# Rescheduling the per-block RWKV preparation steps (lengths, units, bonus, gate, triangle) around the projection matmuls

A Trainium2 kernel in Tile, reviewed for correctness before it was run.

## The reference

~~~python
import math
import jax, jax.numpy as jnp
from jax import lax
import numpy as np
D_MODEL = 1024
BATCH = 1
SEQ = 512
DEPTH = 1
DEC_BATCH = 8
DEC_SEQ = 4
PAST_LEN = 512
PAGE_SIZE = 128
R_HEADS = 8
R_HEAD_DIM = 64
R_WIDTH = R_HEADS * R_HEAD_DIM
DECAY_LORA = 64
AAA_LORA = 64
GATE_LORA = 128
R_COLS = 3 * R_WIDTH + DECAY_LORA + AAA_LORA + GATE_LORA
A_HEADS = 4
A_QK_DIM = 64
A_V_DIM = 2 * A_QK_DIM
A_WIDTH = A_HEADS * A_V_DIM
A_COLS = A_HEADS * (2 * 2 * A_QK_DIM + A_V_DIM)
MIX_WIDTH = R_WIDTH + A_WIDTH
PROJ_COLS = A_COLS + R_COLS
D_FF = 2816
NUM_BUCKETS = 32
MAX_DISTANCE = 128
Q_BLOCK = 128
NORM_EPS = 1e-6
SUBLN_EPS = 1e-5
GN_EPS = 64e-5
N_SUBNORMS = 6
NEG_INF = -1e30
kernel_name = 'hybrid_rwkv7_diffattn_macaron_step'
def rms_norm(x, g, eps):
    xf = x.astype(jnp.float32)
    y = xf * lax.rsqrt(jnp.mean(xf * xf, axis=-1, keepdims=True) + eps)
    return (y * g.astype(jnp.float32)).astype(x.dtype)
def swiglu(x, w_in, w_out):
    gate, up = jnp.split(x @ w_in, 2, axis=-1)
    return (jax.nn.silu(gate) * up) @ w_out
def rel_bias(q_pos, k_pos, table):
    n = jnp.maximum(q_pos[:, None] - k_pos[None, :], 0)
    max_exact = NUM_BUCKETS // 2
    large = max_exact + (jnp.log(jnp.maximum(n, 1).astype(jnp.float32) / max_exact)
                         / math.log(MAX_DISTANCE / max_exact)
                         * (NUM_BUCKETS - max_exact)).astype(jnp.int32)
    large = jnp.minimum(large, NUM_BUCKETS - 1)
    bucket = jnp.where(n < max_exact, n, large)
    return jnp.transpose(table[bucket], (2, 0, 1)).astype(jnp.float32)
def diff_attend(q, k, v, q_pos, k_pos, table, lam):
    bias = rel_bias(q_pos, k_pos, table)
    s = jnp.einsum('bqhmd,bkhmd->bhmqk', q, k).astype(jnp.float32) * (A_QK_DIM ** -0.5)
    s = s + bias[None, :, None]
    s = jnp.where(k_pos[None, :] <= q_pos[:, None], s, NEG_INF)
    p = jax.nn.softmax(s, axis=-1)
    p = p[:, :, 0] - lam * p[:, :, 1]
    return jnp.einsum('bhqk,bkhd->bqhd', p.astype(v.dtype), v)
def diff_attend_blocked(q, k, v, table, lam):
    B, T = q.shape[0], q.shape[1]
    nb = T // Q_BLOCK
    qb = jnp.moveaxis(q.reshape(B, nb, Q_BLOCK, A_HEADS, 2, A_QK_DIM), 1, 0)
    k_pos = jnp.arange(T)
    starts = jnp.arange(nb) * Q_BLOCK
    def one(args):
        q_blk, s0 = args
        return diff_attend(q_blk, k, v, s0 + jnp.arange(Q_BLOCK), k_pos, table, lam)
    out = lax.map(one, (qb, starts))
    return jnp.moveaxis(out, 0, 1).reshape(B, T, A_HEADS, A_V_DIM)
def gather_pages(pool, page_table):
    g = pool[page_table]
    return g.reshape((page_table.shape[0], page_table.shape[1] * pool.shape[1]) + pool.shape[2:])
def wkv_scan(r, w, k, v, kk, a, s0):
    def step(S, inp):
        r_t, w_t, k_t, v_t, kk_t, a_t = inp
        sa = jnp.einsum('bhvk,bhk->bhv', S, -kk_t)
        S = (S * w_t[:, :, None, :] + sa[..., None] * (kk_t * a_t)[:, :, None, :]
             + v_t[..., None] * k_t[:, :, None, :])
        return S, jnp.einsum('bhvk,bhk->bhv', S, r_t)
    xs = tuple(jnp.moveaxis(t, 1, 0) for t in (r, w, k, v, kk, a))
    S, ys = lax.scan(step, s0.astype(jnp.float32), xs)
    return jnp.moveaxis(ys, 0, 1), S
def mixer(h, l, shift0, wkv0, attend, P):
    f32 = jnp.float32
    B, T = h.shape[0], h.shape[1]
    p = h @ P['w_in'][l]
    QK = A_HEADS * 2 * A_QK_DIM
    q = p[..., :QK].reshape(B, T, A_HEADS, 2, A_QK_DIM)
    k = p[..., QK:2 * QK].reshape(B, T, A_HEADS, 2, A_QK_DIM)
    v = p[..., 2 * QK:A_COLS].reshape(B, T, A_HEADS, A_V_DIM)
    lam_init = 0.8 - 0.6 * math.exp(-0.3 * l)
    lam = (jnp.exp(jnp.sum(P['da_lq1'][l].astype(f32) * P['da_lk1'][l].astype(f32)))
           - jnp.exp(jnp.sum(P['da_lq2'][l].astype(f32) * P['da_lk2'][l].astype(f32)))
           + lam_init)
    o = attend(q, k, v, lam)
    o_attn = (rms_norm(o, P['da_subln'][l], SUBLN_EPS) * (1.0 - lam_init)).reshape(B, T, A_WIDTH)
    pr = p[..., A_COLS:]
    prev = jnp.concatenate([shift0[:, None, :].astype(pr.dtype), pr[:, :-1]], axis=1)
    xr = pr + (prev - pr) * P['rw_mu'][l]
    r, kr, vr, w_lo, a_lo, g_lo = jnp.split(
        xr, [R_WIDTH, 2 * R_WIDTH, 3 * R_WIDTH, 3 * R_WIDTH + DECAY_LORA,
             3 * R_WIDTH + DECAY_LORA + AAA_LORA], axis=-1)
    log_w = -jax.nn.softplus(-(P['rw_w0'][l] + jnp.tanh(w_lo) @ P['rw_w2'][l])) - 0.5
    decay = jnp.exp(-jnp.exp(log_w.astype(f32)))
    a = jax.nn.sigmoid(P['rw_a0'][l] + a_lo @ P['rw_a2'][l])
    g = jax.nn.sigmoid(g_lo) @ P['rw_g2'][l]
    def heads(t):
        return t.reshape(B, T, R_HEADS, R_HEAD_DIM).astype(f32)
    kk = heads(kr * P['rw_kk'][l])
    kk = kk / jnp.maximum(jnp.sqrt(jnp.sum(kk * kk, axis=-1, keepdims=True)), 1e-12)
    kr = kr * (1.0 + (a - 1.0) * P['rw_ka'][l])
    rh, kh, vh, ah = heads(r), heads(kr), heads(vr), heads(a)
    y, wkv_new = wkv_scan(rh, heads(decay), kh, vh, kk, ah, wkv0)
    mu = jnp.mean(y, axis=-1, keepdims=True)
    var = jnp.mean(jnp.square(y - mu), axis=-1, keepdims=True)
    yn = ((y - mu) * lax.rsqrt(var + GN_EPS)).reshape(B, T, R_WIDTH)
    yn = yn * P['rw_gn_w'][l].astype(f32) + P['rw_gn_b'][l].astype(f32)
    bonus = jnp.sum(rh * kh * P['rw_rk'][l].astype(f32), axis=-1, keepdims=True) * vh
    o_rwkv = ((yn + bonus.reshape(B, T, R_WIDTH)) * g.astype(f32)).astype(h.dtype)
    out = jnp.concatenate([o_rwkv, o_attn.astype(h.dtype)], axis=-1) @ P['w_out'][l]
    return out, k, v, wkv_new, pr[:, -1]
def layer(x, l, shift0, wkv0, attend, P):
    g = P['norm_gains'][l]
    h = x + 0.5 * rms_norm(swiglu(rms_norm(x, g[0], NORM_EPS), P['ff1_in'][l], P['ff1_out'][l]), g[1], NORM_EPS)
    m, k, v, wkv, shift = mixer(rms_norm(h, g[2], NORM_EPS), l, shift0, wkv0, attend, P)
    h = h + rms_norm(m, g[3], NORM_EPS)
    h = h + 0.5 * rms_norm(swiglu(rms_norm(h, g[4], NORM_EPS), P['ff2_in'][l], P['ff2_out'][l]), g[5], NORM_EPS)
    return h, k, v, wkv, shift
def setup_inputs(seed: int = 0) -> dict:
    key = jax.random.key(seed)
    ks = iter(jax.random.split(key, 40))
    n_pages = PAST_LEN // PAGE_SIZE
    used = DEC_BATCH * n_pages
    n_pool = used + max(1, used // 4)
    def nrm(shape, scale):
        return jax.random.normal(next(ks), shape, jnp.float32) * scale
    inp = {}
    inp['x_prompt'] = nrm((BATCH, SEQ, D_MODEL), 1.0)
    inp['x_sample'] = nrm((DEC_BATCH, DEC_SEQ, D_MODEL), 1.0)
    inp['cache_k'] = nrm((DEPTH, n_pool, PAGE_SIZE, A_HEADS, 2, A_QK_DIM), 1.0)
    inp['cache_v'] = nrm((DEPTH, n_pool, PAGE_SIZE, A_HEADS, A_V_DIM), 1.0)
    inp['page_table'] = jax.random.permutation(next(ks), n_pool)[:used].reshape(DEC_BATCH, n_pages).astype(jnp.int32)
    inp['state_wkv'] = nrm((DEPTH, DEC_BATCH, R_HEADS, R_HEAD_DIM, R_HEAD_DIM), 0.3)
    inp['state_shift'] = nrm((DEPTH, DEC_BATCH, R_COLS), 1.0)
    inp['norm_gains'] = 1.0 + nrm((DEPTH, N_SUBNORMS, D_MODEL), 0.05)
    inp['ff1_in'] = nrm((DEPTH, D_MODEL, 2 * D_FF), D_MODEL ** -0.5)
    inp['ff1_out'] = nrm((DEPTH, D_FF, D_MODEL), D_FF ** -0.5)
    inp['ff2_in'] = nrm((DEPTH, D_MODEL, 2 * D_FF), D_MODEL ** -0.5)
    inp['ff2_out'] = nrm((DEPTH, D_FF, D_MODEL), D_FF ** -0.5)
    inp['w_in'] = nrm((DEPTH, D_MODEL, PROJ_COLS), D_MODEL ** -0.5)
    inp['w_out'] = nrm((DEPTH, MIX_WIDTH, D_MODEL), MIX_WIDTH ** -0.5)
    inp['rel_bias_table'] = nrm((NUM_BUCKETS, A_HEADS), 0.3)
    inp['da_lq1'] = nrm((DEPTH, A_QK_DIM), 0.1)
    inp['da_lk1'] = nrm((DEPTH, A_QK_DIM), 0.1)
    inp['da_lq2'] = nrm((DEPTH, A_QK_DIM), 0.1)
    inp['da_lk2'] = nrm((DEPTH, A_QK_DIM), 0.1)
    inp['da_subln'] = 1.0 + nrm((DEPTH, A_V_DIM), 0.05)
    inp['rw_mu'] = jax.random.uniform(next(ks), (DEPTH, R_COLS), jnp.float32)
    inp['rw_w0'] = nrm((DEPTH, R_WIDTH), 0.5) - 0.5
    inp['rw_w2'] = nrm((DEPTH, DECAY_LORA, R_WIDTH), 0.5 * DECAY_LORA ** -0.5)
    inp['rw_a0'] = nrm((DEPTH, R_WIDTH), 0.1)
    inp['rw_a2'] = nrm((DEPTH, AAA_LORA, R_WIDTH), 0.5 * AAA_LORA ** -0.5)
    inp['rw_g2'] = nrm((DEPTH, GATE_LORA, R_WIDTH), GATE_LORA ** -0.5)
    inp['rw_kk'] = 0.85 + nrm((DEPTH, R_WIDTH), 0.05)
    inp['rw_ka'] = 1.0 + nrm((DEPTH, R_WIDTH), 0.05)
    inp['rw_rk'] = nrm((DEPTH, R_HEADS, R_HEAD_DIM), 0.1)
    inp['rw_gn_w'] = 1.0 + nrm((DEPTH, R_WIDTH), 0.05)
    inp['rw_gn_b'] = nrm((DEPTH, R_WIDTH), 0.01)
    return inp
def reference(x_prompt, x_sample, cache_k, cache_v, page_table, state_wkv, state_shift,
              norm_gains, ff1_in, ff1_out, ff2_in, ff2_out, w_in, w_out, rel_bias_table,
              da_lq1, da_lk1, da_lq2, da_lk2, da_subln, rw_mu, rw_w0, rw_w2, rw_a0, rw_a2,
              rw_g2, rw_kk, rw_ka, rw_rk, rw_gn_w, rw_gn_b):
    P = {'norm_gains': norm_gains, 'ff1_in': ff1_in, 'ff1_out': ff1_out,
         'ff2_in': ff2_in, 'ff2_out': ff2_out, 'w_in': w_in, 'w_out': w_out,
         'da_lq1': da_lq1, 'da_lk1': da_lk1, 'da_lq2': da_lq2, 'da_lk2': da_lk2,
         'da_subln': da_subln, 'rw_mu': rw_mu, 'rw_w0': rw_w0, 'rw_w2': rw_w2,
         'rw_a0': rw_a0, 'rw_a2': rw_a2, 'rw_g2': rw_g2, 'rw_kk': rw_kk,
         'rw_ka': rw_ka, 'rw_rk': rw_rk, 'rw_gn_w': rw_gn_w, 'rw_gn_b': rw_gn_b}
    B = x_prompt.shape[0]
    hp, hs = x_prompt, x_sample
    kps, vps, kss, vss, wps, wss, sps, sss = [], [], [], [], [], [], [], []
    def attend_p(q, k, v, lam):
        return diff_attend_blocked(q, k, v, rel_bias_table, lam)
    for l in range(DEPTH):
        past_k = gather_pages(cache_k[l], page_table)
        past_v = gather_pages(cache_v[l], page_table)
        def attend_s(q, k, v, lam, past_k=past_k, past_v=past_v):
            tp, tn = past_k.shape[1], q.shape[1]
            kf = jnp.concatenate([past_k.astype(k.dtype), k], axis=1)
            vf = jnp.concatenate([past_v.astype(v.dtype), v], axis=1)
            return diff_attend(q, kf, vf, tp + jnp.arange(tn), jnp.arange(tp + tn),
                               rel_bias_table, lam)
        hp, kp, vp, wp, sp = layer(hp, l, jnp.zeros((B, R_COLS), x_prompt.dtype),
                                   jnp.zeros((B, R_HEADS, R_HEAD_DIM, R_HEAD_DIM), jnp.float32),
                                   attend_p, P)
        hs, ks_, vs_, ws_, ss_ = layer(hs, l, state_shift[l], state_wkv[l], attend_s, P)
        kps.append(kp); vps.append(vp); wps.append(wp); sps.append(sp)
        kss.append(ks_); vss.append(vs_); wss.append(ws_); sss.append(ss_)
    return (hp, hs, jnp.stack(kps), jnp.stack(vps), jnp.stack(kss), jnp.stack(vss),
            jnp.stack(wps), jnp.stack(wss), jnp.stack(sps), jnp.stack(sss))
_drawn_inputs = setup_inputs
def setup_inputs(seed=0):
    import zlib
    import numpy as np
    out = dict(_drawn_inputs(seed))
    spreads = {}
    factors = {'da_lk2': 3.493,
     'rw_kk': 22.06,
     'rw_gn_w': 3.241,
     'rw_gn_b': 26.261,
     'da_lq1': 3.057,
     'da_lk1': 4.207,
     'da_subln': 3.77}
    for name, (base, spread) in spreads.items():
        noise = np.random.default_rng([zlib.crc32(name.encode()), seed]).standard_normal(out[name].shape)
        drawn = base * np.exp(spread * noise) if base else spread * noise
        out[name] = __import__('jax').numpy.asarray(drawn.astype(out[name].dtype))
    for name, factor in factors.items():
        out[name] = (out[name] * factor).astype(out[name].dtype)
    return out
~~~

## The kernel before

This version passed the check below.

Parts that the change does not touch are left out, as marked.

~~~python
import math
from contextlib import ExitStack
import numpy as np
import concourse.bass as bass
import concourse.tile as tile
from concourse import mybir
FT = mybir.dt.float32
FR = mybir.dt.float32r
I32 = mybir.dt.int32
AF = mybir.ActivationFunctionType
OP = mybir.AluOpType
PSUM = bass.MemoryType.PSUM
DRAM = bass.MemoryType.DRAM
DM, DFF, SEQ, NB, DT = 1024, 2816, 512, 8, 4
TOK = SEQ + NB * DT
HALF = TOK // 2
KB = DM // 128
FB = DFF // 128
GROUPS = ((0, 6), (6, 11), (11, 16), (16, 22))
KH = KB // 2
NORM_EPS, SUBLN_EPS, GN_EPS = 1e-6, 1e-5, 64e-5
LAM_INIT = 0.8 - 0.6 * math.exp(-0.0)
DECAY = math.exp(-0.5)
NH, HD, CH = 8, 64, 64
NCH = SEQ // CH
AH = 4
NPOOL, PAGES = 40, 4
BIG = 1e30
NRB = 640
BLOCKS = (0, 128, HALF - 128)
MAGIC = 0x5F3759DF - 0x400000
VEC = {}
# ... lines 33 to 35 left out
NVEC = sum(w for _, w in VEC.values())
CST, CSA = {}, {}
# ... lines 38 to 42 left out
NCST = sum(w for _, w in CST.values())
NCSA = sum(w for _, w in CSA.values())
def build(ctx, tc, A):
    nc = tc.nc
    V, S, G, T = nc.vector, nc.scalar, nc.gpsimd, nc.tensor
    const = ctx.enter_context(tc.tile_pool(name="const", bufs=1))
    dram = ctx.enter_context(tc.tile_pool(name="dram", bufs=1, space=DRAM))
    wp = ctx.enter_context(tc.tile_pool(name="wp", bufs=1))
    wk = ctx.enter_context(tc.tile_pool(name="wk", bufs=2))
    pmm = ctx.enter_context(tc.tile_pool(name="pmm", bufs=2, space=PSUM))
    px = ctx.enter_context(tc.tile_pool(name="px", bufs=1, space=PSUM))
    pw = ctx.enter_context(tc.tile_pool(name="pw", bufs=2, space=PSUM))
    pa = ctx.enter_context(tc.tile_pool(name="pa", bufs=3, space=PSUM))
    gains = const.tile([128, 6, KB], FT, name="gains")
    xp_stack = ExitStack()
    x_pool = lambda: xp_stack.enter_context(
        tc.tile_pool(name="xp", bufs=1, side="right", reuse_waits="tile"))
    def load_h(pool, src, s, step):
        hh = pool.tile([128, KB, HALF], FT, name=f"h{s}")
# ... lines 62 to 65 left out
    h_pool = lambda n: h_stack.enter_context(tc.tile_pool(name=n, bufs=1, side="right", reuse_waits="tile"))
    xp = x_pool()
    hp1 = h_pool("hp1")
    h = [hp1.tile([128, KB, HALF], FT, name=f"h{s}") for s in range(2)]
    ones = const.tile([128, 128], FT, name="ones")
# ... lines 71 to 73 left out
    def lead_load(p, k0, k1):
        if len(lead_raw) == p:
            lead_raw.append(wp.tile([128, 4, 256], FT, name="wraw", bufs=3))
# ... lines 77 to 89 left out
    ps = pa.tile([128, 512], FT, name="pb")
    for _ in range(10):
        T.matmul(ps[:, :128], ones, ones, start=True, stop=True)
    cst = const.tile([128, NCST], FT, name="cst")
    vec = const.tile([128, NVEC], FT, name="vec")
    shin = const.tile([128, 14, NB], FT, name="shin")
    tab = const.tile([33, AH], FT, name="tab")
    C = {n: cst[:, o:o + w] for n, (o, w) in CST.items()}
    U = {n: vec[:, o:o + w] for n, (o, w) in VEC.items()}
    ident = C["ident"]
    heads2 = C["heads"].rearrange("p (e x) -> p e x", e=2)[:, :, 0]
    hgains = const.tile([128, 6, KB], FT, name="hgains")
    V.tensor_scalar(hgains, gains, 0.5, None, op0=OP.mult)
    warm = const.tile([128, 1], FT, name="warm")
    S.activation(warm, ones[:, :1], AF.Silu)
    def weights(src, n, wx=None, added=False):
        raw = wp.tile([128, n], FT, name="wraw", bufs=3, padded_shape=[128, 1024])
        nc.sync.dma_start(raw, src)
        wx, slot = (wx[0], dict(tag="fa", bufs=wx[1], padded_shape=[128, 3 * HALF])) if wx else (wp, dict(bufs=4, padded_shape=[128, 1024]))
        hi = wx.tile([128, n], FR, name="whi", **slot)
        S.activation(hi, raw, AF.Copy)
        lo = wx.tile([128, n], FR, name="wlo", **slot)
# ... lines 112 to 125 left out
    def dot(ps, w, xs, k0=0, ins=None):
        n, then = len(xs), None
        rest = norm and norm[0] is None
        if rest:
            norm.pop(0)
        for k in range(n):
            hi, _ = wcols(w, k0 + k)
            with after(then):
                T.matmul(ps, hi, xs[k][0], start=k == 0, stop=False)
                latest[0] = T.matmul(ps, hi, xs[k][1], start=False, stop=False).ins
            if k == 3 and norm and not rest:
                then = ins = norm_step(latest[0], norm)
        with after(ins):
            for k in range(n):
                latest[0] = T.matmul(ps, wcols(w, k0 + k)[1], xs[k][0], start=False, stop=k == n - 1).ins
        if rest and norm and norm[0] is not None:
            norm_step(latest[0], norm)
    def wcols(w, k):
        if isinstance(w[0], list):
# ... lines 145 to 147 left out
    def split(pool, src, name, n=HALF, into=None, **kw):
        hi, lo = into or [pool.tile([128, n], FR, name=name + p, **kw) for p in "hl"]
# ... lines 150 to 152 left out
    def bank():
        return pw.tile([128, 512], FT, name="pb")
    def mbank():
        return pmm.tile([128, 512], FT, name="mm")
    def abank():
        return pa.tile([128, 512], FT, name="pb")
    def xbank():
        return px.tile([128, 512], FT, name="pb")
# ... lines 161 to 170 left out
    def sums4(ps, bank):
        sb = wk.tile([128, HALF], FT, name="sums", tag="pn")
# ... lines 173 to 177 left out
    def inv_sqrt(pt, n, scale=1.0, eps=None, least=None, y=None):
        if y is None:
            v, y, t = [wk.tile([128, n], FT, name=nm, bufs=3, padded_shape=[128, 24]) for nm in ("rv", "ry", "rt")]
        else:
            v, t = [wk.tile([128, n], FT, name=nm, tag="sq") for nm in ("wv", "wt")]
# ... lines 183 to 200 left out
    def spread(y, e, bank=bank):
        if e > 1:
            rx = wk.tile([128, 3 * e, 128 // e], FT, name="rx")
# ... lines 204 to 210 left out
    class Squares:
# ... lines 212 to 215 left out
        def finish(self, src):
            self.end = wk.tile([128, HALF], FT, name="nsq", bufs=1)
            S.activation(self.end, src, AF.Square)
        def add(self, src, eng=V):
            if self.acc is None:
                self.acc = wk.tile([128, HALF], FT, name=f"sqa{self.s}", bufs=1)
                S.activation(self.acc, src, AF.Square)
            else:
                sq = wk.tile([128, HALF], FT, name="sq")
# ... lines 225 to 232 left out
    class Pre:
# ... lines 234 to 236 left out
        def split(self, xp, h, s, m):
            g = gains[:, self.gi, m:m + 1]
            hi = xp.tile([128, HALF], FR, name=f"xh{s}_{m}")
            S.activation(hi, h[s][:, m], AF.Copy, scale=g)
            lo = xp.tile([128, HALF], FR, name=f"xl{s}_{m}")
            V.scalar_tensor_tensor(lo, h[s][:, m], g, hi.bitcast(FT), op0=OP.mult, op1=OP.subtract)
            self.xs[s].append((hi, lo))
        def scale(self, s, iv):
            self.rs[s] = wk.tile([128, HALF], FT, name=f"rpre{s}", bufs=1)
            S.activation(self.rs[s], spread(iv, 1, abank), AF.Copy)
    later, norm, ends, got = [], [], [], [None]
    def close_half(h, s, y, sq, gcol, pre=None, xp=None, spill=None, out=None):
        drain()
        def residual(r, m):
            t = wk.tile([128, HALF], FT, name="pn")
# ... lines 252 to 276 left out
        if s == 1 and pre is not None:
            norm.extend((first, lambda iv: later.append(steps(spread(iv, 1))),
                         None, None, lambda _: inverses(pre.sq[0]), lambda iv: pre.scale(0, iv)))
            ends.extend((lambda _: inverses(pre.sq[1]), lambda iv: pre.scale(1, iv)))
        else:
            later.append(steps(rstd(sq)))
# ... lines 283 to 295 left out
    def opening(ws, xs, take, n=4):
# ... lines 297 to 302 left out
        for i in range(0, len(ws), n):
            banks = [acc_tile() if j < 3 else abank()[:, :HALF] for j in range(min(n, len(ws) - i))]
            for k in range(KB):
                for w, ps in zip(ws[i:i + n], banks):
                    latest[0] = mm3(ps, wcols(w, k), xs[1][k], k == 0, k == KB - 1)
                if norm and k == 2:
                    norm_step(latest[0], norm)
                if ends and i >= n and k == 3:
                    norm_step(latest[0], ends)
            for j, ps in enumerate(banks):
                take(1, i + j, ps)
        norm.extend(ends)
        ends.clear()
    def products(wsrc, x, y, finish, per=1, wx=None, apart=False):
# ... lines 317 to 333 left out
    def combined(pre, h, pool, xp):
        sets = [[None] * KH for _ in range(7)]
        room = [pool.tile([128, 3, HALF], FR, name="fa", bufs=8) for _ in range(8)]
# ... lines 337 to 354 left out
        def mixtures():
            for k in range(KH):
                a11, a12, a21, a22 = h[0][:, k], h[0][:, KH + k], h[1][:, k], h[1][:, KH + k]
                for i, (dst, p, q, op) in enumerate(((a22, a22, a21, OP.subtract), (a21, a11, a21, OP.add),
# ... lines 359 to 361 left out
                    hi, lo = [xp.tile([128, HALF], FR, name=f"s{n}{i}_{k}", tag=f"x{n}{at // KB}_{at % KB}") for n in "hl"]
# ... lines 363 to 365 left out
    def ff(win, wout, pre, h, done, xp, end, lead=None, begin=None, midway=None, ahead_of_end=None):
        with ExitStack() as st:
            pool = lambda n, to=st, **kw: to.enter_context(tc.tile_pool(name=n, bufs=1, reuse_waits="tile", **kw))
# ... lines 369 to 373 left out
            y = [[yp.tile([128, HALF], FT, name=f"y{s}_{m}") for m in range(KB)] for s in range(2)]
# ... lines 375 to 380 left out
            def gu_tile(n):
                return gu.tile([128, HALF], FT, name=n, bufs=4)
# ... lines 383 to 385 left out
            def load(j):
                raw = wp.tile([128, 1024], FT, name="wraw", bufs=3)
                nc.sync.dma_start(raw, win[j, 0])
                t1 = wt.tile([128, 2, 512], FT, name="t1", bufs=3)
                for i in range(2):
                    nc.sync.dma_start(t1[:, i], win[j, 1, :, :512])
                b22 = wt.tile([128, 512], FT, name="b22", bufs=2)
                nc.sync.dma_start(b22, win[j, 1, :, 512:])
                src = win[j, 0]
                G.dma_start(t1, bass.AP(tensor=src.tensor, offset=src.offset,
                                        ap=[[1024, 128], [128 * 1024 + 512, 2], [1, 512]]), accum_op=OP.add)
                loaded[j] = raw, t1, b22
            def factors(j):
                raw, t1, b22 = loaded.pop(j)
                t1f = t1.rearrange("p i x -> p (i x)")
                def two(p, kind, src, n, **kw):
                    hi = p.tile([128, n], FR, name=kind[0], **kw)
                    S.activation(hi, src, AF.Copy)
                    lo = p.tile([128, n], FR, name=kind[1], **kw)
# ... lines 405 to 407 left out
                hi = wp.tile([128, 1024], FR, name="whi", bufs=4)
                S.activation(hi, raw, AF.Copy)
                lo = wp.tile([128, 1024], FR, name="wlo", bufs=4)
# ... lines 411 to 424 left out
            def seven(j):
                a11, a12, na22, s1, s3, s2, ns4 = sets
                for i in range(j, min(j + 2, FB)):
                    if i not in loaded:
                        load(i)
                b, b22, t1, t2 = factors(j)
                def add(dst, p, q, op=OP.add):
                    V.tensor_tensor(dst, p, q, op=op)
# ... lines 433 to 439 left out
                product(z, b, 1, a12)
                g0 = add(gu_tile("up"), z, u2)
                yield
                p = half(acc_tile)
                product(p, t2, 0, s2)
                add(u2, p, u2)
                r = half(abank)
                product(r, t1, 1, s3)
                g1 = add(gu_tile("ga"), r, u2)
                q = half(bank)
                product(q, t1, 0, s1)
                add(u2, q, u2, OP.subtract)
                u1 = add(gu_tile("up"), g1, q, OP.subtract)
                p = half(abank)
                product(p, t2, 1, na22)
                add(g1, p, g1)
                p = half(abank)
                product(p, b22, 0, ns4)
                u0 = add(u2, p, u2)
                hidden(0, g0, u0)
                hidden(1, g1, u1, -1.0)
                yield
            off, ahead = 0, None
            for gi, (j0, j1) in enumerate(GROUPS):
# ... lines 464 to 509 left out
                if lastg:
# ... lines 511 to 514 left out
                    late = [None, (fa, 8), (fa, 8), (pool("wx"), 4)]
                elif gi:
                    ahead = seven(j1)
                    next(ahead)
                group, hid = hid, [[], []]
                def finish(s, m, ps):
# ... lines 521 to 524 left out
                    else:
                        with (tc.high_priority() if lastg and m >= KB - 2 else ExitStack()):
                            V.tensor_tensor(y[s][m], ps, y[s][m], op=OP.add)
                            if lastg and m == KB - 1:
                                sqs[s].finish(y[s][m])
                            elif lastg:
                                sqs[s].add(y[s][m])
                    if lastg and m == KB - 1:
# ... lines 533 to 542 left out
    def first_blocks(take):
# ... lines 544 to 552 left out
        for p in range(KH):
# ... lines 554 to 556 left out
            with tc.high_priority():
                his.append(wp.tile([128, 4, 256], FR, name="whi", bufs=4))
                los.append(wp.tile([128, 4, 256], FR, name="wlo", bufs=4))
# ... lines 560 to 590 left out
    hd = dram.tile([2, 128, KB, HALF], FT, name="h_d")
    rb_d = dram.tile([128, AH * NRB], FT, name="rb_d")
    def distances():
        dp = h_pool("dist")
        oh = dp.tile([33, NRB], FT, name="oh")
        nc.gpsimd.dma_start(oh, A["rbkt"])
        rb = dp.tile([AH, NRB], FT, name="rb")
# ... lines 598 to 601 left out
        rb_1 = dram.tile([AH, NRB], FT, name="rb_1")
# ... lines 603 to 630 left out
    late = mix.enter_context(tc.tile_pool(name="late", bufs=1, reuse_waits="tile"))
    kbs = late.tile([128, 4, 2, 32], FT, name="kbs")
    ars = late.tile([128, 4, 2, 32], FT, name="ars")
    vsm = late.tile([128, 4, 32], FT, name="vsm")
    pce = late.tile([128, NCH, 4], FT, name="pce")
    ps4 = late.tile([128, 4, NB], FT, name="ps4")
    cat_d = dram.tile([4, 128, NCH, 5, CH], FT, name="cat_d")
    bon_d = dram.tile([4, 2, 128, TOK], FT, name="bon_d")
    ch = mix.enter_context(tc.tile_pool(name="ch", bufs=1, reuse_waits="tile"))
    ltm = ch.tile([128, 32, CH], FT, name="ltm", tag="big", padded_shape=[128, 34, CH])
    prep = ExitStack()
    pp = prep.enter_context(tc.tile_pool(name="prep", bufs=1, reuse_waits="tile"))
    pr_ = prep.enter_context(tc.tile_pool(name="prs", bufs=1, reuse_waits="tile"))
    for_gates = [pr_.tile([128, TOK], FR, name=n) for n in ("twh", "sgh", "twl", "sgl")]
    pq = prep.enter_context(tc.tile_pool(name="shifts", bufs=1, reuse_waits="tile"))
    shout = pq.tile([128, 14, 1 + NB], FT, name="shout")
    omka = pp.tile([128, 4], FT, name="omka")
# ... lines 648 to 651 left out
    def projected(i):
        pr = pr_.tile([128, SEQ + 1 + NB * (DT + 1)], FT, name="pr", bufs=6)
        P, Q = pr[:, :SEQ + 1], pr[:, SEQ + 1:].rearrange("p (b t) -> p b t", t=DT + 1)
# ... lines 655 to 673 left out
    def shifted(pr, dst, dsts):
# ... lines 675 to 677 left out
        d = pq.tile([128, TOK], FT, name="dif", bufs=2)
# ... lines 679 to 684 left out
    def shifted_tile(pr, name, pool):
        x = pool.tile([128, TOK], FT, name=name, bufs=2)
# ... lines 687 to 691 left out
    def fifth():
        src = A["w_in"][12 + first_in[4]]
        raw = wp.tile([128, 1024], FT, name="wraw", bufs=3)
# ... lines 695 to 705 left out
    lraw = wp.tile([128, 1024], FT, name="wraw", bufs=3)
    nc.sync.dma_start(lraw, A["lora"])
    lora = []
    for i in range(2):
        part = lraw[:, i * 512:(i + 1) * 512]
        lh = pq.tile([128, 512], FR, name=f"lora_h{i}")
        S.activation(lh, part, AF.Copy)
        ll = pq.tile([128, 512], FR, name=f"lora_l{i}")
        V.tensor_tensor(ll, part, lh.bitcast(FT), op=OP.subtract)
        lora.append((lh, ll))
    x = []
    with tc.high_priority():
        for n, i in enumerate(first_in[:2]):
            late_scales[i]()
            x.append(shifted_tile(prs[n], "xr", pq))
        S.activation(x[0][:HD], x[0][:HD], AF.Tanh)
        S.activation(x[1], x[1], AF.Sigmoid)
        tw, sg = [split(None, t, None, into=for_gates[i::2]) for i, t in enumerate(x)]
    for i in first_in[2:]:
        late_scales[i]()
    def gates(b):
        cols = slice(b * 128, (b + 1) * 128)
        out = []
        for r0, bias in ((0, "w0"), (HD, "a0")):
            t = pp.tile([128, TOK], FT, name=f"sig{r0}", bufs=2)
            for hs in halves:
                ps = abank()[:, :HALF]
                mm3(ps, (lora[0][0][r0:r0 + HD, cols], lora[0][1][r0:r0 + HD, cols]),
                    (tw[0][r0:r0 + HD, hs], tw[1][r0:r0 + HD, hs]), True, True)
                S.activation(t[:, hs], ps, AF.Sigmoid, bias=U[bias][:, b:b + 1])
            out.append(t)
        return out
    def block(b, prk, prr, prv):
        cat = pp.tile([128, NCH, 5, CH], FT, name="cat", bufs=2)
        cu, at = gates(b)
        k = shifted_tile(prk, "k", pp)
        r = shifted_tile(prr, "r", pp)
        shifted(prv, cat[:, :, 2, :], vsm[:, b])
        col = lambda n: U[n][:, b:b + 1]
        cols = slice(b * 128, (b + 1) * 128)
        V.tensor_tensor_scan(cu, C["scan"], cu, 0.0, op0=OP.mult, op1=OP.add)
        pi = pp.tile([128, TOK], FT, name="pi", bufs=2)
        S.activation(pi, cu, AF.Exp, scale=DECAY)
        S.activation(cu, cu, AF.Exp, scale=-DECAY)
        V.tensor_copy(pce[:, :, b:b + 1], c64(cu[:, :SEQ])[:, :, CH - 1:])
        V.tensor_copy(ps4[:, b].rearrange("p (b o) -> p b o", o=1), bt(cu[:, SEQ:])[:, :, DT - 1:])
        sq = pp.tile([128, TOK], FT, name="ksq", bufs=2)
        S.activation(sq, k, AF.Square, scale=col("kk"))
        rn = pp.tile([128, TOK], FT, name="rn", bufs=2)
        kk, am, bb = rn, sq, at
        bon, go = [pp.tile([128, TOK], FT, name="bon", bufs=2) for _ in range(2)]
        held = {}
        def lengths(s):
            if s == 0:
                held["pt"] = bank()
            sums(held["pt"][:, s * 6:], [sq[:, halves[s]]], heads2)
            if s:
                held["iv"] = inv_sqrt(held["pt"], 12, least=1e-24)
        def unit(s):
            hs = halves[s]
            V.scalar_tensor_tensor(rn[:, hs], k[:, hs], col("kk"), spread(held["iv"][:, s * 6:(s + 1) * 6], 2),
                                   op0=OP.mult, op1=OP.mult)
        def keys():
            V.tensor_scalar(am, at, col("ka"), omka[:, b:b + 1], op0=OP.mult, op1=OP.add)
            V.tensor_tensor(k, k, am, op=OP.mult)
            V.scalar_tensor_tensor(am, r, col("rk"), k, op0=OP.mult, op1=OP.mult)
            V.tensor_tensor(bb, kk, bb, op=OP.mult)
            G.tensor_tensor(cat[:, :, 0, :], c64(k[:, :SEQ]), c64(pi[:, :SEQ]), op=OP.mult)
            V.tensor_tensor(cat[:, :, 1, :], c64(bb[:, :SEQ]), c64(pi[:, :SEQ]), op=OP.mult)
            V.tensor_tensor(cat[:, :, 3, 1:], c64(kk[:, :SEQ])[:, :, 1:], c64(cu[:, :SEQ])[:, :, :CH - 1], op=OP.mult)
            V.tensor_copy(cat[:, :, 3, 0:1], c64(kk[:, :SEQ])[:, :, 0:1])
        def bonus(s):
            hs = halves[s]
            ps = bank()[:, :HALF]
            last[0] = T.matmul(ps, C["heads"], am[:, hs], start=True, stop=True).ins
            S.activation(bon[:, hs], ps, AF.Copy)
        def gate(s):
            hs = halves[s]
            ps = abank()[:, :HALF]
            last[0] = mm3(ps, (lora[1][0][:, cols], lora[1][1][:, cols]), (sg[0][:, hs], sg[1][:, hs]), True, True)
            S.activation(go[:, hs], ps, AF.Copy)
        def rest():
            G.tensor_tensor(c64(bon[:, :SEQ]), c64(bon[:, :SEQ]), cat[:, :, 2, :], op=OP.mult)
            G.tensor_tensor(bon[:, SEQ:], bon[:, SEQ:], vsm[:, b], op=OP.mult)
            nc.sync.dma_start(bon_d[b, 0], bon)
            nc.sync.dma_start(bon_d[b, 1], go)
            G.tensor_tensor(cat[:, :, 4, :], c64(r[:, :SEQ]), c64(cu[:, :SEQ]), op=OP.mult)
            V.tensor_tensor(kbs[:, b, 1], k[:, SEQ:], pi[:, SEQ:], op=OP.mult)
            V.tensor_tensor(kbs[:, b, 0], bb[:, SEQ:], pi[:, SEQ:], op=OP.mult)
            V.tensor_tensor(ars[:, b, 1], r[:, SEQ:], cu[:, SEQ:], op=OP.mult)
            V.tensor_tensor(bt(ars[:, b, 0])[:, :, 1:], bt(kk[:, SEQ:])[:, :, 1:], bt(cu[:, SEQ:])[:, :, :DT - 1], op=OP.mult)
            V.tensor_copy(bt(ars[:, b, 0])[:, :, 0:1], bt(kk[:, SEQ:])[:, :, 0:1])
        def triangle(i):
            if i == 0:
                held["lt"] = abank()
            ps = held["lt"]
            for c in range(i * NCH // 2, (i + 1) * NCH // 2):
                for e in range(2):
                    rows = slice(e * HD, (e + 1) * HD)
                    last[0] = T.matmul(ps[rows, c * CH:(c + 1) * CH], cat[rows, c, 1, :], cat[rows, c, 3, :],
                                       start=True, stop=True).ins
            if i:
                V.tensor_tensor(ltm[:, b * NCH:(b + 1) * NCH], c64(ps),
                                C["lmask"].rearrange("p (o t) -> p o t", o=1).to_broadcast([128, NCH, CH]), op=OP.mult)
                nc.sync.dma_start(cat_d[b], cat)
        return dict(l0=[(lengths, 0)], l1=[(lengths, 1)], g0=[(gate, 0)], g1=[(gate, 1)], u0=[(unit, 0)],
                    u1=[(unit, 1), (keys,)], b0=[(bonus, 0)], b1=[(bonus, 1), (rest,)], t0=[(triangle, 0)],
                    t1=[(triangle, 1)])
    def step(*fs):
        def run(_):
            for f in fs:
                for g, *args in f:
                    g(*args)
        return run
    old = None
    for b in range(4):
        if b:
            items, new = zip(*(projected(i) for i in (4 + b, b, 8 + b)))
            proj(*items)
        else:
            new = prs[2:5]
        now = block(b, *new)
        n = lambda *names: step(*((now if len(m) == 2 else old)[m[-2:]] for m in names))
        if b == 0:
            norm.extend((None, None, n("l0"), n("l1", "g0"), n("g1", "u0"), n("u1"), n("b0")))
        elif b < 3:
            norm.extend((n("-b1"), n("l0"), n("l1", "g0"), n("-t0", "u0"), n("-t1", "u1"), n("g1", "b0")))
        else:
            n("-b1", "l0", "l1", "-t0", "-t1", "u0", "u1", "b0", "g0", "g1", "b1", "t0", "t1")(None)
        old = now
    nc.sync.dma_start(A["shifts"], shout)
    prep.close()
    ch2 = mix.enter_context(tc.tile_pool(name="ch2", bufs=1, reuse_waits="tile"))
    umat = ch2.tile([128, 32, CH], FT, name="umat", tag="big", padded_shape=[128, 34, CH])
    c4 = lambda shape, name: ch2.tile(shape, FT, name=name, tag="c4", bufs=4)
    h0, h1 = C["half"][:, 0:1], C["half"][:, 1:2]
    lt = ltm
    ld = c4([128, 32, 32], "ld")
    V.tensor_scalar(ld, lt[:, :, :32], h0, None, op0=OP.mult)
    V.scalar_tensor_tensor(ld, lt[:, :, 32:], h1, ld, op0=OP.mult, op1=OP.add)
    lb = c4([128, 32, 32], "lb")
    V.transpose(lb, ld.rearrange("p n t -> p t n"))
    X = c4([128, 32, 32], "X")
    V.memset(X, 0.0)
    V.memset(X.rearrange("p t s -> p (t s)")[:, ::33], 1.0)
    tmp = c4([128, 32 * 32], "tmp")
    for j in range(31):
        n, m = 31 - j, j + 1
        tv = tmp[:, :n * m].rearrange("p (t s) -> p t s", s=m)
        V.tensor_tensor(tv, lb[:, j + 1:, j:j + 1].to_broadcast([128, n, m]),
                        X[:, j:j + 1, :m].to_broadcast([128, n, m]), op=OP.mult)
        V.tensor_tensor(X[:, j + 1:, :m], X[:, j + 1:, :m], tv, op=OP.subtract)
    u0 = ld
    V.transpose(u0.rearrange("p n t -> p t n"), X)
    tt = lb
    V.transpose(tt.rearrange("p n s -> p s n"), X.rearrange("p t s -> p s t"))
    V.tensor_scalar(umat[:, :, :32], u0, h0, None, op0=OP.mult)
    V.tensor_scalar(umat[:, :, 32:], u0, h1, None, op0=OP.mult)
    qm = tmp.rearrange("p (n s) -> p n s", s=32)
    def merged():
        for g in range(2):
            ps = bank()
            for n in range(16):
                for e in range(2):
                    i, o = slice(e * 64, e * 64 + 32), slice(e * 64 + 32, e * 64 + 64)
                    T.matmul(ps[o, n * 32:(n + 1) * 32], lt[i, g * 16 + n, 32:], tt[i, g * 16 + n, :],
                             start=True, stop=True)
            for e in range(2):
                o = slice(e * 64 + 32, e * 64 + 64)
                V.tensor_copy(qm[o, g * 16:(g + 1) * 16], ps[o].rearrange("p (n s) -> p n s", s=32))
            yield
        for g in range(2):
            ps = bank()
            for n in range(16):
                for e in range(2):
                    i, o = slice(e * 64 + 32, e * 64 + 64), slice(e * 64, e * 64 + 32)
                    T.matmul(ps[o, n * 32:(n + 1) * 32], qm[i, g * 16 + n, :], u0[i, g * 16 + n, :], start=True, stop=True)
            for e in range(2):
                o = slice(e * 64, e * 64 + 32)
                V.tensor_scalar(umat[o, g * 16:(g + 1) * 16, 32:], ps[o].rearrange("p (n s) -> p n s", s=32), -1.0, None,
                                op0=OP.mult)
            yield
    res = mix.enter_context(tc.tile_pool(name="res", bufs=1, reuse_waits="tile"))
    yr = res.tile([128, 4, TOK], FT, name="yr")
    sets = mix.enter_context(tc.tile_pool(name="sets", bufs=1, reuse_waits="tile"))
    s4 = lambda shape, name: sets.tile(shape, FT, name=name, tag="set", bufs=2)
    q_f = mix.enter_context(tc.tile_pool(name="q", bufs=1, reuse_waits="tile")).tile([128, AH, TOK], FT, name="q_f")
    o_at = q_f
    seq = ExitStack()
    sq_ = seq.enter_context(tc.tile_pool(name="seq", bufs=2, reuse_waits="tile"))
    gm = C["gmask"].rearrange("p (o t) -> p o t", o=1).to_broadcast([128, 4, 128])
    rows4 = lambda ps: ps[:, :256].rearrange("p (b v) -> p b v", v=HD)
    def ahead(c, bank):
        kbv = sq_.tile([128, 4, 3, CH], FT, name="kbv")
        nc.sync.dma_start(kbv, cat_d[:, :, c, 0:3].rearrange("b p s t -> p b s t"))
        ar = sq_.tile([128, 2 * HALF], FT, name="ar", bufs=4)[:, :512].rearrange("p (b s t) -> p b s t", b=4, s=2)
        nc.sync.dma_start(ar, cat_d[:, :, c, 3:].rearrange("b p s t -> p b s t"))
        kb, vc = kbv[:, :, 0:2].rearrange("p b s t -> p b (s t)"), kbv[:, :, 2]
        gg, kv = [(c4 if c % 3 else s4)([128, 1024], "set") for _ in range(2)]
        g = gg.rearrange("p (e b t) -> p e b t", e=2, b=4)
        kbt = kv[:, :512].rearrange("p (b e k) -> p b e k", b=4, e=2)
        vs = kv[:, 512:].rearrange("p (e b k) -> p b e k", b=4, e=2)
        pair = [bank() for _ in range(2)]
        for b in range(4):
            for e in range(2):
                rows = slice(e * HD, (e + 1) * HD)
                T.matmul(pair[e][:, b * 128:(b + 1) * 128], kb[rows, b], ar[rows, b], start=True, stop=True)
        for e in range(2):
            V.tensor_tensor(g[:, e], pair[e].rearrange("p (b t) -> p b t", t=128), gm, op=OP.mult)
        ps = bank()
        for b in range(4):
            T.transpose(ps[:, b * 128:(b + 1) * 128], kb[:, b], ident)
        S.activation(kbt.rearrange("p b e k -> p (b e k)"), ps, AF.Copy)
        ps = bank()
        for b in range(4):
            T.transpose(ps[:CH, b * 128:(b + 1) * 128], vc[:, b], ident)
        S.activation(vs[:CH], ps[:CH].rearrange("p (b e k) -> p b e k", b=4, e=2), AF.Copy)
        ps = bank()
        for b in range(4):
            for e in range(2):
                T.matmul(ps[e * HD:(e + 1) * HD, b * HD:(b + 1) * HD], g[:CH, e, b, :CH], vs[:CH, b, e],
                         start=True, stop=True)
        akv = sq_.tile([128, 4, HD], FT, name="akv", bufs=2)
        S.activation(akv, rows4(ps), AF.Copy)
        return ar, g, kbt, vs, akv
    def chunk(c, state, ar, g, kbt, vs, rhs):
        if c:
            ps = bank()
            for b in range(4):
                for e in range(2):
                    rows = slice(e * HD, (e + 1) * HD)
                    T.matmul(ps[rows, b * HD:(b + 1) * HD], ar[rows, b, 0], state[rows, b], start=True, stop=True)
            V.tensor_tensor(rhs, rows4(ps), rhs, op=OP.add)
        ps = bank()
        for b in range(4):
            for e in range(2):
                rows = slice(e * HD, (e + 1) * HD)
                T.matmul(ps[rows, b * HD:(b + 1) * HD], umat[rows, b * NCH + c], rhs[rows, b], start=True, stop=True)
        S.activation(vs[CH:, :, 0], rows4(ps)[:CH], AF.Copy, scale=-1.0)
        V.tensor_scalar(vs[CH:, :, 1], rows4(ps)[CH:], -1.0, None, op0=OP.mult)
        ps = bank()
        for b in range(4):
            for e in range(2):
                T.matmul(ps[e * HD:(e + 1) * HD, b * HD:(b + 1) * HD], kbt[:, b, e], vs[:, b, e], start=True, stop=True)
        new = sq_.tile([128, 4, HD], FT, name="state")
# ... lines 951 to 963 left out
    qp = qkv.enter_context(tc.tile_pool(name="qkv", bufs=1, reuse_waits="tile"))
    k_f = qp.tile([128, AH, TOK], FT, name="k_f")
    vtok = qp.tile([128, 4, 512], FT, name="vtok")
    vnew = qp.tile([32, 512], FT, name="vnew")
# ... lines 968 to 976 left out
    def project(b):
# ... lines 978 to 982 left out
        vf = qp.tile([128, 1, TOK], FT, name="vf")
# ... lines 984 to 993 left out
    pt_i = late.tile([1, NB * PAGES], I32, name="pt_i")
    nc.sync.dma_start(pt_i, A["pages"])
    at = {}
    def pages(src, n, j0, i):
        t = wp.tile([128, 2, 512], FT, name=f"pg{i}", tag="whi" if i % 2 else "wlo", bufs=4)
# ... lines 999 to 1004 left out
    state = sq_.tile([128, 4, HD], FT, name="state")
# ... lines 1006 to 1024 left out
    ap_ = att.enter_context(tc.tile_pool(name="att", bufs=2, side="right", reuse_waits="tile"))
    dl = ap_.tile([64, 2], FT, name="dl", bufs=1)
# ... lines 1027 to 1030 left out
    ex = late.tile([128, 2], FT, name="ex")
    S.activation(ex, ps[:, :2], AF.Exp)
    nl = late.tile([128, 2], FT, name="nl")
# ... lines 1034 to 1036 left out
    toep = ap_.tile([128, AH, 512], FT, name="toep", bufs=1)
# ... lines 1038 to 1040 left out
    def scores(i, qb):
        n = (qb + 1) * 128
        z2 = ap_.tile([128, 4], FT, name="z2", bufs=4)
# ... lines 1044 to 1048 left out
        for m, ps in enumerate(both):
            sc = ap_.tile([128, 512], FT, name=f"sc{m}", bufs=3 - m)
# ... lines 1051 to 1060 left out
    def weighted(i, qb, p):
# ... lines 1062 to 1065 left out
        pt = ap_.tile([128, 512], FT, name="pt", bufs=2)
# ... lines 1067 to 1072 left out
    sm = att.enter_context(tc.tile_pool(name="smp", bufs=1, side="right", reuse_waits="tile"))
    def sample_steps():
        s0 = []
        for i in range(2):
            t = wp.tile([128, 2, NB, HD], FT, name="s0", tag="wraw", bufs=3)
# ... lines 1078 to 1084 left out
        gs = sm.tile([128, 4, 64], FT, name="gs")
# ... lines 1086 to 1088 left out
        ard = sm.tile([128, 4 * NB * 16 + 16], FT, name="ard", tag="vx")
# ... lines 1090 to 1101 left out
        sx = sm.tile([128, 4 * 128], FT, name="sx", tag="vx")
# ... lines 1103 to 1107 left out
        xsv = sm.tile([128, 4, 2, 32], FT, name="xsv")
# ... lines 1109 to 1118 left out
        kvt = sm.tile([128, 4, HD], FT, name="kvt")
        vst = sm.tile([128, 4, HD], FT, name="vst")
        z0 = sm.tile([128, 4, HD], FT, name="z0")
# ... lines 1122 to 1142 left out
        for it in range(3):
# ... lines 1144 to 1149 left out
            zn = sm.tile([128, 4, HD], FT, name="zn")
# ... lines 1151 to 1163 left out
        for b in range(4):
            yield
            vx = sm.tile([128, NB, HD], FT, name="vx")
# ... lines 1167 to 1176 left out
    sa = att.enter_context(tc.tile_pool(name="sat", bufs=1, side="right", reuse_waits="tile"))
    def past_steps():
        csa = wp.tile([128, NCSA], FT, name="csa", tag="wraw", bufs=3, padded_shape=[128, 1024])
        nc.sync.dma_start(csa, A["csa"])
        CA = {n: csa[:, o:o + w] for n, (o, w) in CSA.items()}
        qz = sa.tile([128, AH, NB, 32], FT, name="qz")
# ... lines 1183 to 1188 left out
        tb4 = sa.tile([128, AH], FT, name="tb4")
        for t in range(4):
            nc.sync.dma_start(tb4[t * 32:(t + 1) * 32], A["table"])
        lb = sa.tile([128, 4, AH, 8], FT, name="lbias")
        for i in range(AH):
            V.tensor_scalar(lb[:, :, i], CA["tsel"].rearrange("p (b h x) -> p b h x", b=4, h=AH)[:, :, i], tb4[:, i:i + 1], None, op0=OP.mult)
        bias = sa.tile([128, SEQ], FT, name="bias")
# ... lines 1196 to 1199 left out
        biasn = sa.tile([128, 2, 32], FT, name="biasn")
# ... lines 1201 to 1205 left out
        lamc = sa.tile([128, 1], FT, name="lamc")
        V.tensor_scalar(lamc, CA["msel"][:, 1:2], nl[:, 1:2], CA["msel"][:, 0:1], op0=OP.mult, op1=OP.add)
        yield
        for gq in range(2):
# ... lines 1210 to 1226 left out
            sc = sa.tile([128, TOK], FT, name="ssc")
            z = sa.tile([128, 4], FT, name="sz")
# ... lines 1229 to 1237 left out
            cmb = sa.tile([128, 128], FT, name="cmb")
# ... lines 1239 to 1242 left out
            ptt = sa.tile([128, PAGES, 128], FT, name="ptt", tag="ptt")
# ... lines 1244 to 1246 left out
            ptn = sa.tile([32, 128], FT, name="ptn")
# ... lines 1248 to 1260 left out
            ov = sa.tile([128, 512], FT, name="ov", tag="ptt")
# ... lines 1262 to 1268 left out
    subg = late.tile([128, 1], FT, name="subg")
# ... lines 1270 to 1275 left out
    def room(s, i):
        if s == 0:
            t = sq_.tile([128, 2, HALF], FR, name="oh0", tag="ar", bufs=4)
            return t[:, 0], t[:, 1]
        if i % 2 == 0:
            kept["hi"] = sq_.tile([128, 2, HALF], FR, name="oh1", tag="kbv", padded_shape=[128, 2, 384])
        return kept["hi"][:, i % 2], o1.tile([128, HALF], FR, name="ol1", bufs=4)
    def mixed(s, bank, tbank):
        hs = halves[s]
        rows = parts[s]
        orp = (ch, ch2)[s].tile([128, 2, 4, HALF], FR, name=f"orp{s}", tag="big")
        acc = tbank()
        for b in range(4):
# ... lines 1289 to 1292 left out
            sq = wk.tile([128, HALF], FT, name="gsq", tag="sq")
# ... lines 1294 to 1296 left out
        for b in range(4):
            yc = yr[:, b, hs]
            bon, go = wk.tile([128, HALF], FT, name="bonr", tag="pn"), wk.tile([128, HALF], FT, name="gor", tag="sq")
# ... lines 1300 to 1308 left out
    def attended(s, bank, tbank):
# ... lines 1310 to 1312 left out
        for i in range(AH):
            sq = wk.tile([128, HALF], FT, name="fsq", tag="nsq", bufs=1)
# ... lines 1315 to 1324 left out
    def output(s):
        for j in range(3):
            t = (s4 if j == 2 else c4)([128, 3, HALF], f"my{s}_{j}")
            y[s].extend(t[:, m] for m in range(3))
        for m in range(KB):
            w = weights(A["w_out"][m], 1024)
# ... lines 1331 to 1369 left out
    o1 = o1s.enter_context(tc.tile_pool(name="oa1", bufs=1, reuse_waits="tile"))
# ... lines 1371 to 1376 left out
    hd2 = dram.tile([2, 128, KB, HALF], FT, name="h2_d")
# ... lines 1378 to 1457 left out
OUTS = {"y": (2, 128, KB, HALF), "k": (AH, 128, TOK), "v": (AH, 128, TOK), "wkv_p": (128, 4, HD),
# ... lines 1459 to 1472 left out
def make(arrays):
    import concourse.bacc as bacc
    nc = bacc.Bacc("TRN2", target_bir_lowering=False, num_devices=1)
    A = {k: nc.dram_tensor(f"in_{k}_dram", v.shape, mybir.dt.from_np(v.dtype), kind="ExternalInput").ap()
         for k, v in arrays.items()}
    for k, shp in OUTS.items():
        A[k] = nc.dram_tensor(f"out_{k}_dram", shp, FT, kind="ExternalOutput").ap()
# ... lines 1480 to 1489 left out
~~~

## The change

The four head-pair blocks of the recurrent mixer each run small steps; those of the first three used to be spread over the projection of the following block, with the bonus tail and triangle carried one block further. The new order runs all of block 0 at once, before the projection of block 1. It finishes block 1's bonus inside the next projection and leaves only block 1's triangles for the one after. The last block's straight-line sequence is reordered so that its key path and bonus come early and the remaining gate and triangle matmuls follow.

~~~diff
--- before.py
+++ after.py
@@ -826,13 +826,15 @@
             new = prs[2:5]
         now = block(b, *new)
         n = lambda *names: step(*((now if len(m) == 2 else old)[m[-2:]] for m in names))
         if b == 0:
-            norm.extend((None, None, n("l0"), n("l1", "g0"), n("g1", "u0"), n("u1"), n("b0")))
-        elif b < 3:
-            norm.extend((n("-b1"), n("l0"), n("l1", "g0"), n("-t0", "u0"), n("-t1", "u1"), n("g1", "b0")))
+            n("l0", "l1", "u0", "u1", "b0", "g0", "g1", "b1", "t0", "t1")(None)
+        elif b == 1:
+            norm.extend((None, n("l0"), n("l1", "g0"), n("u0"), n("u1", "g1"), n("b0"), n("b1")))
+        elif b == 2:
+            norm.extend((n("-t0"), n("l0"), n("l1", "g0"), n("-t1", "u0"), n("u1", "g1"), n("b0")))
         else:
-            n("-b1", "l0", "l1", "-t0", "-t1", "u0", "u1", "b0", "g0", "g1", "b1", "t0", "t1")(None)
+            n("-b1", "l0", "l1", "u0", "u1", "-t0", "-t1", "b0", "b1", "g0", "g1", "t0", "t1")(None)
         old = now
     nc.sync.dma_start(A["shifts"], shout)
     prep.close()
     ch2 = mix.enter_context(tc.tile_pool(name="ch2", bufs=1, reuse_waits="tile"))
~~~

## The check

The check is the build for the chip, then a run in the instruction-level simulator with its race detector on. The run must end, and the outputs must be finite and agree with the reference within bounds. The ways it can end:

A. it passes
B. a data race: two accesses to the same memory (SBUF, PSUM or DRAM) that nothing orders, a PSUM bank conflict among them
C. a semaphore race: a wait that different increments can meet, or an increment or clear that is not ordered with a wait and can change what the wait sees
D. deadlock or hang: instructions wait on each other for ever, whether the build finds the cycle, the simulator stops, or the run times out
E. NaN or inf turns up in an output or on the way
F. wrong values: finite, but they differ from the reference by more than the check allows
G. a read of memory that was never written or still holds another tile's data, or an access out of bounds
H. the build refuses the kernel: no space, an operand or instruction that the hardware rules do not allow, or a check of the builder such as low-precision accumulation
I. the chip stops the program with an error

## The review, before the run

**Step coverage.** `n(...)` unpacks its generator at once, so `now` and `old` are bound when the list is built. Each block must run l0, l1, u0, u1, b0, b1, g0, g1, t0 and t1 once.
- Block 0 runs all ten directly.
- Block 1 runs eight in its own list, and t0/t1 as `-t0`, `-t1` in the b == 2 list.
- Block 2 runs seven in its own list, and `-b1`, `-t0`, `-t1` in the last call.
- Block 3 runs all ten.

Nothing is lost or doubled.

**Queue drain.** Three projected items over two halves should give six `dot` calls (`proj` is not shown).
- The b == 1 list has seven entries with one leading `None`. The first `dot` pops it and runs l0 at its end, and the other five take one step each.
- The b == 2 list has six entries for six calls.

Both lists empty before the next block is built.

**Rotating tiles.**
- `cat` has two slots. Block 1's last read, the store in `-t1`, is issued during the projection for block 3, before block 3 writes its own `cat`. Safe.
- `sig0`, `sig64`, `k`, `r`, `pi`, `ksq` and `rn` have two slots, and at most blocks b-1 and b are alive. Safe.
- `bon` and `go` share the name "bon" with two slots, so one block fills the tag. Block 1's `rest` runs before block 2's g0. Block 2's `-b1` leads the last call. Safe between blocks.

**PSUM.** `held["lt"]` for block 1 now stays open from `-t0` to `-t1`, across l0, l1 and g0. Only g0 takes another `abank`, so two of three banks are live. `held["pt"]` spans l0 to l1 as before. Every matmul in `triangle` is a complete start/stop group on its own rows and columns, so nothing accumulates across the gap.

**Order inside a block.** These edges must hold in program order:
- l1 before u0, for `held["iv"]`: true everywhere.
- u1 (with `keys`) before b0 and t0, for `am` and `cat[:, :, 1]` and `cat[:, :, 3]`: true everywhere.
- b0 before b1, since `rest` multiplies all of `bon`: true everywhere.
- g0 and g1 before b1, because b1 is `[(bonus, 1), (rest,)]` and `rest` issues `nc.sync.dma_start(bon_d[b, 1], go)`.

The last edge, block by block:
- Block 0: `"b0", "g0", "g1", "b1"`. Holds.
- Block 1: g0 in the third entry, g1 in the fifth, b1 in the seventh. Holds.
- Block 2: g0 and g1 in its list, `-b1` in the next call. Holds.
- Block 3: `"b0", "b1", "g0", "g1", "t0", "t1"`. Broken. The old call had `"b0", "g0", "g1", "b1"`.

For b = 3 the store of `go` is therefore traced before either `S.activation(go[:, hs], ps, AF.Copy)`. No earlier line writes that tile. Tile derives dependencies from program order, so it sees a read followed by writes: gate waits for the store, not the store for gate.

The store reads all 544 columns of a tile with no contents. Its place in the tag last belonged to block 2's `bon` or `go`. The simulator refuses bytes that still belong to an earlier tile, and the build may object first because the slot is only given at a first write.

If the program could run on, `bon_d[3, 1]` would hold stale data. The output gate of the last two heads would then be wrong, since nothing stores `go` again.

**Least trusted place:** the position of b1 in the b == 3 call.

A 2%, B 2%, C 1%, D 6%, E 2%, F 4%, G 76%, H 6%, I 1%

Forecast: G

## The result

The version read memory that it had not written, or went out of bounds.

~~~text
RuntimeError: Attempt to read data for sbuf tensor bon_6644 (id: 851) accessed memory that's potentially conflicting with
  - hd1l_3978 (line 149, 
~~~

## The repair

A later version passed the same check. Against the failing version:

~~~diff
--- before.py
+++ after.py
@@ -827,19 +827,19 @@
         now = block(b, *new)
         n = lambda *names: step(*((now if len(m) == 2 else old)[m[-2:]] for m in names))
         if b == 0:
             n("l0", "l1", "u0", "u1", "b0", "g0", "g1", "b1", "t0", "t1")(None)
         elif b == 1:
             norm.extend((None, n("l0"), n("l1", "g0"), n("u0"), n("u1", "g1"), n("b0"), n("b1")))
         elif b == 2:
             norm.extend((n("-t0"), n("l0"), n("l1", "g0"), n("-t1", "u0"), n("u1", "g1"), n("b0")))
         else:
-            n("-b1", "l0", "l1", "u0", "u1", "-t0", "-t1", "b0", "b1", "g0", "g1", "t0", "t1")(None)
+            n("-b1", "l0", "l1", "u0", "u1", "-t0", "-t1", "b0", "g0", "g1", "b1", "t0", "t1")(None)
         old = now
     nc.sync.dma_start(A["shifts"], shout)
     prep.close()
     ch2 = mix.enter_context(tc.tile_pool(name="ch2", bufs=1, reuse_waits="tile"))
     umat = ch2.tile([128, 32, CH], FT, name="umat", tag="big", padded_shape=[128, 34, CH])
     c4 = lambda shape, name: ch2.tile(shape, FT, name=name, tag="c4", bufs=4)
     h0, h1 = C["half"][:, 0:1], C["half"][:, 1:2]
     lt = ltm
     ld = c4([128, 32, 32], "ld")
~~~

## Why

**The fault.** In `block`, one closure stores what two others produce. `rest` contains `nc.sync.dma_start(bon_d[b, 1], go)`, and `go` is written only by `S.activation(go[:, hs], ps, AF.Copy)` in `gate`. The step table hides this edge: g0 and g1 are `gate`, while b1 is `[(bonus, 1), (rest,)]`. Running b1 therefore also runs the store of `go`.

In the b == 3 call the change wrote `"b0", "b1", "g0", "g1", "t0", "t1"`. The order traced for the last block is then:
1. `bonus(0)` and `bonus(1)` write both halves of `bon`.
2. `rest` multiplies `bon`, stores it, and then issues the store of `go`.
3. `gate(0)` and `gate(1)` write `go`.

At step 2 no earlier instruction has written block 3's `go`. Tile builds its waits from the order in which the code is traced. It sees a read followed by two writes, so it can make `gate` wait for the store but has no reason to make the store wait for `gate`.

**The message.** It names an SBUF tensor `bon_6644`. Both tiles in `bon, go = [pp.tile([128, TOK], FT, name="bon", bufs=2) for _ in range(2)]` carry the name "bon", so a tile bound to `go` is reported that way. In block 3 the tile bound to `bon` is written in full by b0 and b1 before `rest` reads it. That leaves `go`, whose only reader among the printed lines is this store.

The conflicting owner printed is `hd1l_3978 (line 149`. Line 149 is inside `split`, which allocates pairs named `name + p` for p in "hl". So at least some of the bytes under the unwritten tile still counted as belonging to a much earlier low-half operand, not to this tile.

**The repair.** One line changes: the b == 3 call becomes `"b0", "g0", "g1", "b1", "t0", "t1"`. Both halves of `go` are now written before `rest` stores it, so the store has a producer to wait for. This is a cure, because the true data edge now exists in the trace and `bon_d[3, 1]` receives the gate of its own block.

The rest of the change is innocent, since the repaired version keeps it and passes:
- Block 0's straight-line call has `"g0", "g1", "b1"`.
- Block 1's list puts g0 third, g1 fifth and b1 last.
- Block 2's list holds g0 and g1, and its b1 follows as `-b1` at the head of the last call.
- In the last call, moving `-t0` and `-t1` behind u1 is also kept.

**Not settled.** The message is cut off inside its first owner's entry, so any later entries are unknown. Why that owner is an early `hd1l` tile, and not a block 2 tile of the same tag, is not shown. It depends on when the store was issued, and no printed text says when. The message, as far as it is printed, also does not name the reading instruction. The store is identified from the code and from the one-line repair.

## On a chip

Yes, by the code: nothing orders the store after `gate`, so `bon_d[3, 1]` would receive whatever bytes were in SBUF. The output gate of the last two heads would then be wrong, since no printed line stores `go` again. This rests on the code alone; no run on a chip is shown.

## The review in hindsight

The forecast G and its cause were right. The deciding step was to write down which closure consumes what another produces, "g0 and g1 before b1, because b1 is `[(bonus, 1), (rest,)]`", and then to test that edge block by block instead of only counting that each step runs once.

One supporting sentence is not borne out by the part of the message that is printed: "Its place in the tag last belonged to block 2's `bon` or `go`." It assumed that the store would be issued in its traced place, after block 2's steps. The message lists `hd1l_3978`, a tile made by `split`, as the first owner. That no earlier write of the tile makes the store wait should have warned against naming the owner of its bytes. The verdict did not depend on it.

## What to carry to other kernels

When steps are bundled under short names and reordered by listing those names, expand each name and write down which tiles it reads and which it writes, then check every producer-before-consumer edge in every branch. A count that each step runs once says nothing about order. Tile derives its dependencies from the order of the traced program, so a read placed before its only write is not made to wait for that write. Here three of the four block schedules kept the edge and the fourth broke it.
